# A change to a kernel

A Trainium2 kernel in raw Bass. Each change is traced through the code before it is run; then its result is given, and at the end why.

## The inputs

From the reference program:

~~~python
D_MODEL = 1024
BATCH = 1
SEQ = 512
DEPTH = 1
DEC_BATCH = 8
DEC_SEQ = 8
PAST_LEN = 2048
PAGE_SIZE = 128
N_HEADS_A = 8
HEAD_DIM_A = 64
ROT_DIM = HEAD_DIM_A // 4
ROPE_THETA = 500000.0
N_HEADS_IDX = 4
IDX_DIM = 64
IDX_W_SCALE = (N_HEADS_IDX * IDX_DIM) ** -0.5
TOPK_MAX = 256
Q_BLOCK = 128
N_HEADS_B = 4
KEY_DIM_B = 128
VAL_DIM_B = 128
CHUNK_B = 16
WIDTH_A = N_HEADS_A * HEAD_DIM_A
WIDTH_B = N_HEADS_B * VAL_DIM_B
KEYW_B = N_HEADS_B * KEY_DIM_B
D_FF = ((8 * D_MODEL // 3 + 127) // 128) * 128
EPS = 1e-6
IN_SIZES = (WIDTH_A, WIDTH_A, WIDTH_A, N_HEADS_IDX * IDX_DIM, IDX_DIM, N_HEADS_IDX, KEYW_B, KEYW_B, WIDTH_B, WIDTH_B, D_MODEL, D_MODEL)
IN_OFFSETS = tuple(int(o) for o in np.cumsum(IN_SIZES)[:-1])
N_IN = int(sum(IN_SIZES))
kernel_name = 'dsa_hgrn2_gated_macaron_step'
~~~

The reference program's inputs, by name, type and shape:

~~~text
x_prompt: float32 [1, 512, 1024]
x_sample: float32 [8, 8, 1024]
cache_k: float32 [1, 160, 128, 8, 64]
cache_v: float32 [1, 160, 128, 8, 64]
cache_idx_k: float32 [1, 160, 128, 64]
state_hgrn: float32 [1, 8, 4, 128, 128]
page_table: int32 [8, 16]
ffn1_norm: float32 [1, 1024]
ffn1_w_gate: float32 [1, 1024, 2816]
ffn1_w_up: float32 [1, 1024, 2816]
ffn1_w_down: float32 [1, 2816, 1024]
mix_norm: float32 [1, 1024]
w_in: float32 [1, 1024, 5956]
q_norm: float32 [1, 64]
k_norm: float32 [1, 64]
hgrn_lb: float32 [2, 512]
hgrn_o_norm: float32 [1, 128]
w_proj_attn: float32 [1, 512, 1024]
w_proj_hgrn: float32 [1, 512, 1024]
w_out: float32 [1, 1024, 1024]
ffn2_norm: float32 [1, 1024]
ffn2_w_gate: float32 [1, 1024, 2816]
ffn2_w_up: float32 [1, 1024, 2816]
ffn2_w_down: float32 [1, 2816, 1024]
~~~

## The kernel

This version passes the check below. Parts that the changes do not touch are left out, as marked.

~~~python
from contextlib import ExitStack
import numpy as np
import concourse.bass as bass
from concourse import mybir
F32 = mybir.dt.float32
F32R = mybir.dt.float32r
BF16 = mybir.dt.bfloat16
I32 = mybir.dt.int32
ALU = mybir.AluOpType
ACT = mybir.ActivationFunctionType
AX_X = mybir.AxisListType.X
P = 128
D = 1024
SEQ = 512
NB, NQ = 8, 8
NS = NB * NQ
T = NS + SEQ
HT = T // 2
PAST, PAGE = 2048, 128
NPG = PAST // PAGE
HA, DH = 8, 64
HI, DI = 4, 64
ROT = DH // 4
HR = ROT // 2
TOPK = 256
TOPK_P = min(TOPK, SEQ // 4)
TOPK_S = min(TOPK, (PAST + NQ) // 4)
HB, KD, VD = 4, 128, 128
FF = ((8 * D // 3 + 127) // 128) * 128
EPS = 1e-6
# ... lines 31 to 38 stand in the diff
OQ, OK_, OV, OIQ, OIK, OIW, OHQ, OHF, OHI, OHG, OGA, OGB = IN_OFF[:12]
NT = 1 + SEQ // P
TILE_AT = [0] + [NS + P * i for i in range(SEQ // P)]
IDX_SCALE = float((HI * DI) ** -0.5)
UNIT = 16 * P
N_IDX = HI * DI + DI + HI
NRAW = 3
BLOCK = 4 * P
RAWB, HIB, SUMB, LANDS = 12, 8, 6, 6
PRODUCTS = (("A", 0, 0, 0), ("S", 0, 1, 4), ("A", 1, 2, 2), ("S", 1, 0, 5), ("A", 3, 3, 7), ("S", 3, 1, 3), ("S", 2, 0, 6))
def ffn_order():
    order = []
    for g, n in enumerate(GROUPS):
        done = 0
        for j in range(n):
            order.append(("gu", FIRST[g] + j))
            upto = DC * (j + 1) // n if g else 0
            order += [("down", DC * (g - 1) + c) for c in range(done, upto)]
            done = upto
    return order + [("down", DC * (len(GROUPS) - 1) + c) for c in range(DC)]
def gate_quarter(n):
    return (3, 2, 0, 1)[n // 2]
def weight_units(w):
# ... lines 62 to 64 left out
    def ffn(f):
        gate, up, down = f"ffn{f}_w_gate", f"ffn{f}_w_up", f"ffn{f}_w_down"
        for what, i in ffn_order():
            if what == "gu":
                at = i * P
                units.append((f"gu{f}", i, 2 * DC * P,
                              [(0, DC, P, cols(gate, (0, D), at, P)), (DC * P, DC, P, cols(up, (0, D), at, P))]))
            else:
                g, c = divmod(i, DC)
                rows = (FIRST[g] * P, (FIRST[g] + GROUPS[g]) * P)
                units.append((f"down{f}", i, GROUPS[g] * P, [(0, GROUPS[g], P, cols(down, rows, c * P, P))]))
    def w_in(kind, i, at, n):
        units.append((kind, i, DC * n, [(0, DC, n, cols("w_in", (0, D), at, n))]))
# ... lines 78 to 80 left out
    for i, (at, n) in enumerate(TOKEN_COLS):
# ... lines 82 to 95 left out
    for g in range(DC // 2):
        units.append(("out", g, DC * 256, [(0, DC, 256, cols("w_out", (0, D), 256 * g, 256))]))
    ffn(2)
    return units
TOKEN_COLS = [(OIQ, 256), (OIK, DI + HI), (OK_, 256), (OK_ + 256, 256), (OQ, 256), (OV, 256),
# ... lines 101 to 109 left out
C_ID, C_ONE = 0, P
C_COS = C_ONE + P
C_SIN = C_COS + NT * HR
C_OWN = C_SIN + NT * HR
# ... lines 114 to 122 left out
def constants():
# ... lines 124 to 134 left out
    own = np.kron(np.eye(NB), np.ones((NQ, NQ)))
    for at in (0, NS):
# ... lines 137 to 155 left out
def build(nc, w, out):
    units = weight_units(w)
    U = len(units)
    at_unit = {(kind, i): u for u, (kind, i, _, _) in enumerate(units)}
    def landed(u):
        return 16 * sum(len(units[v][3]) for v in range(u % LANDS, u + 1, LANDS))
    def form_of(kind, i):
        if kind[:2] == "gu" and i >= PLAIN[int(kind[2])]:
            return "S"
        return "D" if kind[:4] == "down" else "M"
# ... lines 166 to 169 left out
    for u, (kind, i, n, _) in enumerate(units):
        form = FORM[u]
        blocks = {"M": 4, "S": 7, "D": -(-n // BLOCK)}[form]
# ... lines 173 to 177 left out
        raw_owner += [u] * (2 if form == "D" else 4)
# ... lines 179 to 193 left out
        OUT_AT.append(OUT_AT[-1] + (4 if form == "S" else 1 if kind[:2] == "gu" else 0))
    SUMS_OF = {u: n // 4 for n, (u, b) in enumerate(sum_owner) if b == 1}
    ORDER = {f: [(what, i, at_unit[f"{what}{f}", i]) for what, i in ffn_order()] for f in (1, 2)}
    def next_sums(f, j):
        return at_unit[f"gu{f}", j + 1] if j + 1 < NJ and j + 1 >= PLAIN[f] else None
    sems = {}
    with ExitStack() as ctx:
# ... lines 201 to 205 left out
        def sb(name, shape, dtype=F32, at=None):
            size = int(np.prod(shape[1:])) * (2 if dtype == BF16 else 4)
            size = (size + 31) // 32 * 32
            where = place[0] if at is None else at
            if at is None:
                place[0] += size
            assert where + size <= nc.sbuf_usable_end, (name, where + size)
            return nc.alloc_sbuf_tensor_at(name, shape, dtype, offset=where), where + size
        ps = ctx.enter_context(nc.psum_tensor("ps", [P, 8, 512], F32))
        flat = ps[:, :, :].rearrange("p b n -> p (b n)")
        cst, _ = sb("cst", [P, C_END])
        lmask, _ = sb("lmask", [P, len(LEVELS) * P], I32)
        gains, _ = sb("gains", [P, 3, DC])
        gain_q, _ = sb("gain_q", [P, 2, DH])
        bound, _ = sb("bound", [P, 2, HB])
        gain_o, _ = sb("gain_o", [P, 1])
        lbs, _ = sb("lbs", [P, 2, HB])
        page_row, _ = sb("page_row", [P, PG16], I32)
        kv_row, _ = sb("kv_row", [P, PG4], I32)
        rows_b, _ = sb("rows_b", [P, 4 * P], BF16)
        ident_b, _ = sb("ident_b", [P, P], BF16)
        n_at = place[0]
        n_hi, _ = sb("n_hi", [P, DC, T], F32R)
        n_lo, _ = sb("n_lo", [P, DC, T], F32R)
        b_hi, _ = sb("b_hi", [P, DC // 2, 8, HT], F32R, at=n_at)
        raw_at = place[0]
        raw, _ = sb("raw", [P, RAWB, BLOCK])
        w_lo, _ = sb("w_lo", [P, RAWB, BLOCK], F32R, at=raw_at)
        w_hi, _ = sb("w_hi", [P, HIB, BLOCK], F32R)
        small, _ = sb("small", [P, 96])
        stat, _ = sb("stat", [P, 24])
        eps_col = small[:, 63:64]
        rms, _ = sb("rms", [P, T])
        rms_tok, _ = sb("rms_tok", [P, 2, NT])
        x_at = place[0]
        xT, _ = sb("xT", [P, DC, T])
        qT, e = sb("qT", [P, 4, T], at=x_at)
        kT, _ = sb("kT", [P, 4, T], at=e)
        free_at = place[0]
        HID = 12
        hid_hi, e = sb("hid_hi", [P, HID, T], F32R, at=free_at)
        hid_at = e
        hid_lo, e = sb("hid_lo", [P, HID, T], F32R, at=e)
        snap, e = sb("snap", [P, 3, HT], at=e)
        sg, e = sb("sg", [P, 2, T], at=e)
        hf, e = sb("hf", [P, T], at=e)
        b_at = e
        b_lo, e = sb("b_lo", [P, DC // 2, 8, HT], F32R, at=e)
        b_f, e = sb("b_f", [P, DC // 2, 8, HT], at=b_at)
        sum_at = e
        sum_f, e = sb("sum_f", [P, SUMB, BLOCK], at=e)
# ... lines 257 to 263 stand in the diff
        stage, e = sb("stage", [P, 2, NT, 256], at=free_at)
        score_s, e = sb("score_s", [P, HALF_S + NQ], at=e)
        kept_s, q_blk_at = sb("kept_s", [P, HALF_S + NQ], at=e)
        e = q_blk_at
        score_p, bias_at = sb("score_p", [P, 256 + 384 + 512], at=e)
        bias_p_at = bias_at + 4224
        bias_p, e = sb("bias_p", [P, 128 + 256 + 384 + 512], BF16, at=bias_p_at)
        iw_tok, e = sb("iw_tok", [P, NT, HI], at=e)
        oT, e = sb("oT", [P, HB, T], at=e)
        mix_at = e
        iqT, e = sb("iqT", [DI, HI, T], at=mix_at)
        ikT, e = sb("ikT", [DI, T], at=e)
        tmp, e = sb("tmp", [P, NT * 256], at=e)
        ipT, e = sb("ipT", [P, 8, 512], at=e)
        ipage, e = sb("ipage", [P, PG16, 8 * DI], at=e)
        rel, e = sb("rel", [P, 4, 512], at=e)
        pick, e = sb("pick", [NS, 2, P], at=mix_at - 4 * HB * T)
        weigh, e = sb("weigh", [P, 2, NS], at=e)
# ... lines 282 to 295 left out
        g_head, e = sb("g_head", [P, 3, HT], at=e)
# ... lines 297 to 311 left out
        g_ring, _ = sb("g_ring", [P, 2, 2 * T], at=v_at)
        g_last, _ = sb("g_last", [P, 2 * T], at=a_end)
# ... lines 314 to 319 left out
        listed, _ = sb("listed", [P, TOPK_S], at=e)
# ... lines 321 to 344 left out
        ones = cst[:, C_ONE:C_ONE + P]
# ... lines 346 to 354 left out
        def g_piece(i):
            n, at = i // 4, i % 4 * HT
            return g_head[:, i % 3, :] if i < IN_HEADS else g_out(n)[:, at:at + HT]
# ... lines 358 to 366 left out
        def bank_pair(b):
            return ps[:, b:b + 2, 0:HT]
        def raw_unit(u, of):
            r = raw_first[u] % RAWB
            return of[:, r:r + (2 if FORM[u] == "D" else 4), :].rearrange("p b n -> p (b n)")
# ... lines 372 to 383 left out
        def product_done(u, b):
            fine = {"M": 0, "S": 6, "D": -(-units[u][2] // BLOCK) - 1}[FORM[u]]
# ... lines 386 to 395 left out
        def halves(ap):
            return ap.rearrange("p (h t) -> p h t", h=2)
# ... lines 398 to 412 left out
        for i, (at, n) in enumerate(TOKEN_COLS):
            if at == OIQ:
                new = [(DI, iqT[:, h, :], slice(h * DI, (h + 1) * DI)) for h in range(HI)]
            elif at == OIK:
                new = [(DI, ikT[:, :], slice(0, DI))]
            elif at < OV:
                first = (at - (OK_ if at >= OK_ else OQ)) // P
                dst = kT if at >= OK_ else qT
                new = [(P, dst[:, first + a, :], slice(a * P, (a + 1) * P)) for a in range(2)]
# ... lines 422 to 428 left out
        def stores(i):
# ... lines 430 to 432 left out
            elif OK_ <= at < OIQ:
# ... lines 434 to 444 left out
        S = sem
        def linker(eng, name):
            chain = S(name)
            count = [0]
            def link(ins):
                count[0] += 1
                ins.then_inc(chain, 1)
                eng.wait_ge(chain, count[0])
            return link
        def rows(t):
            return NS if t == 0 else P
        def cols(t):
            return slice(TILE_AT[t], TILE_AT[t] + rows(t))
        DOWNS = DC * len(GROUPS)
        LAST = DOWNS - DC
        X_READ, X_FFN1, X_OUT = DC, DC + DOWNS, 2 * DC + DOWNS
        def down_bank(f, i):
            return 2 * (i % 2) if f == 2 and i >= LAST + 2 else 4 + 2 * (i % 2)
# ... lines 463 to 469 stand in the diff
        SCORE_AT = {2: 0, 3: 256, 4: 640}
        def index_dma(n):
            half, g, i = n // 8, n // 4 % 2, n % 4
            return 2 * (4 * g + i) + half
        @block.sync
        def _(sp):
            def load_unit(u):
                last = raw_first[u] + (1 if FORM[u] == "D" else 3) - RAWB
                if last >= 0:
                    sp.wait_ge(S("unit_done"), raw_owner[last] + 1)
                for at, k, n, src in units[u][3]:
                    if FORM[u] == "S":
                        r = (raw_first[u] + at // BLOCK) % RAWB
                        dst = raw[:, r:r + 2, :].rearrange("p b (k n) -> p (b k) n", n=n)
                    else:
                        dst = raw_unit(u, raw)[:, at:at + k * n].rearrange("p (k n) -> p k n", k=k)
                    sp.dma_start(dst, src).then_inc(S(f"w_landed{u % LANDS}"), 16)
# ... lines 487 to 502 left out
            def store_piece(i):
                sp.wait_ge(S("gate_out"), i + 1)
                at = i % 4 * HT
                sp.dma_start(g_home(i // 4)[:, at:at + HT], g_piece(i)).then_inc(S(f"head_stored{i % 3}"), 16)
            for u in range(NRAW, U):
                n = u - NRAW - at_unit["gate", 0]
# ... lines 509 to 515 left out
        def _(pool):
            pool.memset(eps_col, EPS).then_inc(S("eps_in"), 1)
            done = [0]
            def lows(last):
                while done[0] <= min(last, U - 1):
# ... lines 521 to 529 left out
                    elif FORM[u] == "D":
# ... lines 531 to 572 left out
            def attention_pages():
# ... lines 574 to 583 left out
                for n in range(UNITS_IN_HEADS, 8):
                    lows(min(at_unit["gate", n] + 2, at_unit["proj", 0]))
# ... lines 586 to 593 left out
                    for a in range(2):
                        ins = pool.tensor_tensor(part[:, a, :], part[:, a, :], rms[:, :], ALU.mult)
# ... lines 596 to 598 left out
                pool.wait_ge(S("unit_done"), at_unit["gate", 7] + 1)
# ... lines 600 to 604 left out
                for pair in range(1, 4):
# ... lines 606 to 608 left out
                    for n in range(1, 8):
# ... lines 610 to 613 left out
                        if pair == 3 and n == 3:
                            lows(at_unit["proj", 1])
                for m in range(24 - LEFT + V_RING, 32):
                    value_group(m)
                for q in (2, 3):
                    pool.wait_ge(S(f"quarter_in{q}"), X_IN[q] + 16)
                    for n in range(2):
                        for a in range(2):
                            part = gates[:, GATES_AT[q] + n, a, :]
                            ins = pool.tensor_tensor(part, part, rms[:, :], ALU.mult)
# ... lines 624 to 633 left out
            def index_pages():
                last = at_unit["gu1", NJ - 1]
# ... lines 636 to 639 left out
                for n in range(PG16):
                    lows(last + 4 + n if n < DC else at_unit["tok", (n - DC) // 4])
# ... lines 642 to 646 left out
            lows(at_unit["tok", 2])
            pool.wait_ge(S("iq_low"), 1)
            pool.dma_start(iq_s[DI:P, :, :], iq_s[0:DI, :, :]).then_inc(S("iq_both"), 16)
            def feature_scales(g):
                for r in range(3):
                    lows(at_unit["feat", 3 * g + r] + 1)
                    for a in range(2):
# ... lines 654 to 656 left out
                        pool.tensor_tensor(z, z, rms[:, :], ALU.mult).then_inc(S("feat_scaled"), 1)
# ... lines 658 to 660 left out
            lows(at_unit["gate", 0])
            def decays(g):
                for L in range(1, len(LEVELS)):
                    for a in range(2):
                        b = LEVELS[L]
                        end, mid, first, right = level_views(2 * g + a, L)
# ... lines 667 to 669 left out
                        pool.tensor_tensor(first, first, end, ALU.mult).then_inc(S(f"decayed{a}"), 1)
# ... lines 671 to 679 left out
            for g in range(2):
                decays(g)
                lows(at_unit["gate", 2 * g + 2 if g == 0 else 4])
                state_store(2 * g)
                state_store(2 * g + 1)
            lows(at_unit["gate", 5])
# ... lines 686 to 688 left out
        def _(act):
            done = [0]
            def round_next():
# ... lines 692 to 700 left out
                else:
# ... lines 702 to 704 left out
                    elif FORM[u] == "D":
# ... lines 706 to 711 left out
            def split(last):
                while done[0] < len(HI_OPS) and HI_OPS[done[0]][0] <= last:
                    round_next()
            def split_until(block):
                while done[0] < len(HI_OPS):
                    u, b = HI_OPS[done[0]]
                    if hi_first[u] + b + (3 if FORM[u] == "M" else 0) > block:
                        break
                    round_next()
            def halved(k, c):
                act.wait_ge(S("x_version"), NORM_BASE[k] + c + 1)
                act.activation(chunk_of(k, n_hi, b_hi, c), xT[:, c, :], ACT.Copy, scale=gains[:, k, c:c + 1]).then_inc(S("n_hi_done"), 1)
            def squared(k, c):
                if DC * k + c >= 2:
                    act.wait_ge(S("sq_added"), DC * k + c - 1)
                act.activation(sq[:, c % 2, :], xT[:, c, :], ACT.Square).then_inc(S("sq_done"), 1)
            def chunk(k, c):
                halved(k, c)
                squared(k, c)
            def norm(k):
# ... lines 732 to 739 stand in the diff
            def silu(G):
                act.wait_ge(S("gate_scaled1"), G + 1)
                act.activation(sg[:, G % 2, :], sg[:, G % 2, :], ACT.Silu).then_inc(S("gate_done"), 1)
            def hid_high(G):
                act.wait_ge(S("hf_done"), G + 1)
                act.activation(hid_hi[:, G % NJ % HID, :], hf[:, :], ACT.Copy).then_inc(S("hid_hi_done"), 1)
            def snapshot(u, m):
                n = SUMS_OF[u]
                act.wait_ge(S("prod_done"), PROD_AT[u] + (0, 1, 3)[m] + 1)
                if n:
                    before = sum_owner[4 * (n - 1)][0]
                    act.wait_ge(S("gu_out"), OUT_AT[before] + (1, 3, 2)[m])
                bank = gu_bank(units[u][1]) + (0, 1, 0)[m]
                act.activation(snap[:, m, :], ps[:, bank, 0:HT], ACT.Copy).then_inc(S("snapped"), 1)
            def fourth(u, G):
                act.wait_ge(S("prod_done"), PROD_AT[u] + 5)
                act.wait_ge(S("hid_done"), G)
                act.activation(hf[:, 0:HT], ps[:, gu_bank(units[u][1]) + 3, 0:HT], ACT.Copy).then_inc(S("snapped"), 1)
            def ffn(f, G0, k_next):
# ... lines 759 to 765 stand in the diff
                        snapshot(u, 1)
                        if tail is not None:
                            hid_high(tail)
                        split_until(first + 10)
                        snapshot(u, 2)
                        fourth(u, G)
                        split_until(first + 12)
                        silu(G)
                        tail = G
                    elif what == "gu":
                        if i == 0:
                            norm(0 if f == 1 else 2)
                        if tail is not None:
                            hid_high(tail)
                        if f == 1:
                            turned_sums(0, i)
                        silu(G)
                        tail = G
                    else:
                        if tail is not None:
                            hid_high(tail)
                            tail = None
                        c = i - LAST
                        if c < 0:
# ... lines 790 to 795 stand in the diff
                    chunk(k_next, DC - 1)
            def y_out(c):
                act.wait_ge(S("x_turned"), DC + c + 1)
                act.activation(yout[0:NS, 0, c * P:(c + 1) * P], ps[0:NS, 5 + 2 * (c % 2), 0:P],
                               ACT.Copy).then_inc(S("y_out_s"), 1)
                first = {3: 0, 5: 4, 7: 6}
                if c in first:
                    part = slice(first[c] * P, (c + 1) * P)
                    act.wait_ge(S("y_out_p"), c + 1)
                    act.dma_start(out[0][0].rearrange("(t p) d -> p t d", p=P)[:, :, part],
                                  yout[:, 1:NT, part]).then_inc(S("stored0"), 16)
                if c in (5, 7):
                    part = slice(0 if c == 5 else 6 * P, (c + 1) * P)
                    act.wait_ge(S("y_out_s"), c + 1)
                    act.dma_start(out[1].rearrange("b q d -> (b q) d")[:, part],
                                  yout[0:NS, 0, part]).then_inc(S("stored0"), 16)
            def token_major():
                split(at_unit["tok", 1] + 1)
                act.wait_ge(S("unit_done"), at_unit["tok", 1] + 1)
                act.wait_ge(S("inv_done"), 2)
                for i in range(2):
                    first, n = i * HI * DI, TOKEN_COLS[i][1]
                    for t in range(NT):
                        ins = act.activation(stage[:, i, t, :n], ps[:, t, first:first + n], ACT.Copy,
                                             scale=rms_tok[:, 1, t:t + 1])
                    ins.then_inc(S("stage_done"), 1)
                split(at_unit["tok", 3])
# ... lines 823 to 825 left out
                for i in range(2, NTOK):
                    u = at_unit["tok", i]
# ... lines 828 to 833 left out
                    for t in range(NT):
                        at = TOKEN_AT[i] + 256 * t
                        ins = act.activation(stage[:, i % 2, t, :n], flat[:, at:at + n], ACT.Copy, scale=rms_tok[:, 1, t:t + 1])
# ... lines 837 to 839 left out
                    split(u + 2)
# ... lines 841 to 844 left out
                    if i in NORMED:
                        act.wait_ge(S("qk_ss"), NORMED.index(i) + 1)
                        act.activation(small[:, 20:40], small[:, 0:20], ACT.Sqrt, scale=1.0 / DH,
                                       bias=eps_col).then_inc(S("qk_rms"), 1)
# ... lines 849 to 899 left out
            def features(g):
# ... lines 901 to 903 left out
                act.wait_ge(S("unit_done"), at_unit["tok", i] + 1)
# ... lines 905 to 908 left out
                for t in range(NT):
                    at = 256 * t
                    ins = act.activation(stage[:, i % 2, t, :], flat[:, at:at + 256], ACT.Copy, scale=rms_tok[:, 1, t:t + 1])
                ins.then_inc(S("stage_done"), 1)
                split(at_unit["tok", i] + 2)
                def shaped(r):
                    for a in range(2):
                        h = 2 * g + a
                        act.wait_ge(S("feat_scaled"), 6 * g + 2 * r + a + 1)
                        if r == 0:
                            act.activation(decay[:, h, :], key[:, h, :], ACT.Sigmoid)
                            ins = act.activation(key[:, h, :], key[:, h, :], ACT.Sigmoid, scale=-1.0)
# ... lines 921 to 924 left out
                for r in range(3):
                    u = at_unit["feat", 3 * g + r]
# ... lines 927 to 929 left out
                    for a in range(2):
                        act.activation(halves((key, query, out_gate)[r][:, 2 * g + a, :]), bank_pair(4 * ((r + 1) % 2) + 2 * a),
                                       ACT.Copy).then_inc(S("feat_raw"), 1)
                    split(u + 2)
                    shaped(r)
            def gate_out(i):
                n = i // 4
                if i % 4 == 3:
                    act.wait_ge(S("unit_done"), at_unit["gate", n] + 1)
# ... lines 939 to 942 left out
                elif n == 6:
                    act.wait_ge(S("gate_stored0"), 16)
                bank = head_bank(i) if i < IN_HEADS else 6 if i == IN_HEADS else 7
                act.activation(g_piece(i), ps[:, bank, 0:HT], ACT.Copy).then_inc(S("gate_out"), 1)
                if i % 4 == 3:
                    split(at_unit["gate", n] + 2)
# ... lines 949 to 957 left out
            def own_values(h):
# ... lines 959 to 963 left out
                for b in range(NB):
                    ins = act.activation(v_own[:, a, b, :], stage[0:NS, g, 0, a * VD:(a + 1) * VD], ACT.Copy,
                                         scale=cst[0:NS, C_OWN + NQ * b:C_OWN + NQ * b + 1])
# ... lines 967 to 994 left out
            def output_norm():
                act.wait_ge(S("o_sq_used"), HB)
                act.activation(halves(o_rms[:, :]), bank_pair(0), ACT.Sqrt, scale=1.0 / VD,
                               bias=eps_col).then_inc(S("o_rms_done"), 1)
            def prompt_attention():
# ... lines 1000 to 1007 left out
                for m in range(STEPS):
# ... lines 1009 to 1015 left out
                    for e in range(2):
                        ins = act.activation(prob_p[:, e, :width], ps[:, 2 * (m % 2) + e, :width], ACT.Exp, scale=DH ** -0.5,
                                             bias=stat[:, st + 2 + e:st + 3 + e], accum_out=stat[:, st + 4 + e:st + 5 + e])
# ... lines 1019 to 1032 left out
            def sample_attention():
# ... lines 1034 to 1039 left out
                def probabilities(pair):
# ... lines 1041 to 1043 left out
                    for half in range(2):
                        part = slice(HALF_S * half, HALF_S * half + HALF_S)
                        act.activation(prob[:, part], flat[:, part], ACT.Exp, scale=DH ** -0.5, bias=stat[:, 9:10],
                                       accum_out=stat[:, 10 + half:11 + half]).then_inc(S(f"sp_exp{half}"), 1)
                    act.activation(prob[:, PAST:], ps[:, 6, 0:NS], ACT.Exp, scale=DH ** -0.5, bias=stat[:, 9:10],
# ... lines 1049 to 1066 left out
                    for g in range(8 * pair + 2, min(8 * pair + 10, 32)):
                        keys(g)
                probabilities(3)
                turned(3)
            def projections():
                for g in range(DC // 2):
                    split(at_unit["proj", g] + 1)
                    act.wait_ge(S(f"quarter_in{g}"), X_IN[g] + 16)
                    if g >= 2:
                        act.wait_ge(S("gate_scaled"), 8 - UNITS_IN_HEADS + g - 1)
                    part = gates[:, GATES_AT[g]:GATES_AT[g] + 2, :, :]
                    act.activation(part, part, ACT.Sigmoid).then_inc(S("gates_done"), 1)
                for g in range(DC // 2):
                    split(at_unit["out", g] + 1)
                    if g:
                        chunk(2, 2 * g - 2)
                        chunk(2, 2 * g - 1)
# ... lines 1084 to 1089 stand in the diff
            for c in range(DC):
                halved(0, c)
                if c == 4:
                    split(0)
            split(1)
            for c in range(DC):
                squared(0, c)
            split(2)
            ffn(1, 0, 1)
            act.wait_ge(S("bound_in"), 1)
            act.activation(bound[:, :, :], bound[:, :, :], ACT.Sigmoid).then_inc(S("bound_done"), 1)
            act.wait_ge(S("x_version"), X_FFN1)
            act.dma_start(scratch_x, xT[:, :, :].rearrange("p c t -> p (c t)")).then_inc(S("x_moved"), 16)
            split(at_unit["tok", 0] + 1)
            norm(1)
            token_major()
            stored_out(NTOK - 1)
# ... lines 1107 to 1110 left out
            split(at_unit["feat", 5] + 2)
# ... lines 1112 to 1136 left out
        def _(dve):
# ... lines 1138 to 1155 left out
            def sq_add(k, c):
                n = DC * k + c
                sqsum = sqsums[k]
                dve.wait_ge(S("sq_done"), n + 1)
                if c == 0:
                    dve.tensor_copy(sqsum[:, :], sq[:, 0, :]).then_inc(S("sq_added"), 1)
                else:
                    dve.wait_ge(S("sq_added"), n)
                    dve.tensor_tensor(sqsum[:, :], sqsum[:, :], sq[:, c % 2, :], ALU.add).then_inc(S("sq_added"), 1)
            def norm(k):
                dve.wait_ge(S("rms_done"), k + 1)
                if k == 1:
                    dve.reciprocal(rms_tok[:, 1, :], rms_tok[:, 0, :])
                dve.reciprocal(rms[:, :], rms[:, :]).then_inc(S("inv_done"), 1)
                dve.wait_ge(S("inv_done"), k + 1)
            def x_sums(k, i):
                even, odd = gains[:, k, 2 * i:2 * i + 1], gains[:, k, 2 * i + 1:2 * i + 2]
                x1, x2 = halves(xT[:, 2 * i, :]), halves(xT[:, 2 * i + 1, :])
# ... lines 1174 to 1179 left out
            def x_sums_low(k, i):
                dve.wait_ge(S("x_summed"), DC // 2 * (k // 2) + i + 1)
                dve.wait_ge(S("x_sum_hi"), DC // 2 * (k // 2) + i + 1)
                dve.tensor_tensor(b_lo[:, i, 4:8, :], b_f[:, i, 4:8, :], b_hi[:, i, 4:8, :].bitcast(F32),
                                  ALU.subtract).then_inc(S("x_sum_done"), 1)
# ... lines 1185 to 1222 left out
            def plain_out(u, j, G, between):
                bank = gu_bank(j)
                dve.wait_ge(S("unit_done"), u + 1)
                row = halves(rms[:, :])
                if G:
                    dve.wait_ge(S("hid_done"), G)
                dve.tensor_tensor(halves(sg[:, G % 2, :]), bank_pair(bank), row, ALU.mult).then_inc(S("gate_scaled1"), 1)
                dve.tensor_tensor(halves(hf[:, :]), bank_pair(bank + 2), row, ALU.mult).then_inc(S("gu_out"), 1)
# ... lines 1231 to 1233 left out
            def sums_out(u, j, G, between):
                bank, n = gu_bank(j), SUMS_OF[u]
                gate, up = halves(sg[:, G % 2, :]), halves(hf[:, :])
                dve.wait_ge(S("snapped"), 4 * n + 1)
                dve.wait_ge(S("prod_done"), PROD_AT[u] + 3)
                dve.tensor_tensor(gate[:, 0, :], snap[:, 0, :], ps[:, bank + 2, 0:HT], ALU.add).then_inc(S("gu_out"), 1)
# ... lines 1240 to 1242 left out
                dve.tensor_tensor(gate[:, 1, :], snap[:, 2, :], ps[:, bank + 1, 0:HT], ALU.add).then_inc(S("gu_out"), 1)
                dve.wait_ge(S("gu_out"), OUT_AT[u] + 2)
                dve.tensor_tensor(sg[:, G % 2, :], sg[:, G % 2, :], rms[:, :], ALU.mult).then_inc(S("gate_scaled1"), 1)
                dve.wait_ge(S("hid_done"), G)
                dve.wait_ge(S("unit_done"), u + 1)
                dve.tensor_tensor(up[:, 1, :], snap[:, 1, :], ps[:, bank, 0:HT], ALU.add).then_inc(S("gu_out"), 1)
                dve.tensor_tensor(up[:, 0, :], up[:, 0, :], ps[:, bank, 0:HT], ALU.add).then_inc(S("gu_out"), 1)
                dve.wait_ge(S("gu_out"), OUT_AT[u + 1])
                link(dve.tensor_tensor(hf[:, :], hf[:, :], rms[:, :], ALU.mult))
# ... lines 1252 to 1256 left out
            def ffn(f, G0, x0, k_next):
                tail = None
                for what, i, u in ORDER[f]:
                    G, first = G0 + i, hi_first[u]
                    if what == "gu":
                        ahead = next_sums(f, i)
                        if FORM[u] == "S":
                            sums_low(first + 6)
                            if ahead is not None:
                                weight_sums(ahead, (0, 1))
                            if tail is not None:
                                hid_low(tail)
                            def between():
                                if ahead is not None:
                                    weight_sums(ahead, (2, 3))
                                sums_low(first + 10)
                            sums_out(u, i, G, between)
                        else:
                            if ahead is not None:
                                weight_sums(ahead, (0, 1, 2, 3))
                            if tail is not None:
                                hid_low(tail)
                            if f == 1:
                                x_sums(0, i)
                            if i == 0:
# ... lines 1282 to 1289 stand in the diff
                            plain_out(u, i, G, between)
                        tail = G
                        if f == 1 and i == 0:
                            small_tables()
                        continue
                    sums_low(first + 7)
                    if tail is not None:
                        hid_low(tail)
                        tail = None
                    c = i % DC
                    dve.wait_ge(S("unit_done"), u + 1)
                    if i >= DC:
                        dve.wait_ge(S("x_version"), x0 + i - DC + 1)
                    dve.scalar_tensor_tensor(halves(xT[:, c, :]), bank_pair(down_bank(f, i)), 0.5,
                                             halves(xT[:, c, :]), ALU.mult, ALU.add).then_inc(S("x_version"), 1)
                    if i >= LAST and k_next is not None:
                        dve.wait_ge(S("x_version"), x0 + i + 1)
                        low(k_next, c)
                        sq_add(k_next, c)
                    if f == 2 and i > LAST:
# ... lines 1310 to 1322 left out
            def token_major():
                for i, (at, n) in enumerate(TOKEN_COLS):
# ... lines 1325 to 1334 left out
                    elif at == OIK:
# ... lines 1336 to 1338 left out
                    elif at < OV:
# ... lines 1340 to 1471 left out
            def heads(g):
# ... lines 1473 to 1520 left out
                for a in range(2):
# ... lines 1522 to 1540 left out
                    elif g == 1:
# ... lines 1542 to 1558 left out
            def o_scale(h):
                dve.wait_ge(S("o_spread"), h + 1)
                dve.wait_ge(S("o_gated"), h + 1)
                dve.tensor_tensor(halves(oT[:, h, :]), halves(oT[:, h, :]), bank_pair(6), ALU.mult).then_inc(S("o_scaled"), 1)
# ... lines 1563 to 1619 left out
            def sample_attention():
# ... lines 1621 to 1627 left out
                def maxima_of(pair, at, first, banks):
                    dve.wait_ge(S("kp_used"), 8 * pair + 2 * (first + banks))
                    if pair:
                        dve.wait_ge(S("att_exp"), STEPS + pair)
                    link(dve.tensor_reduce(stat[:, at:at + 1], flat[:, 512 * first:512 * (first + banks)], AX_X, ALU.max))
# ... lines 1633 to 1676 left out
                def keys_of(pair, first):
                    for g in range(first, min(8 * pair + 9, 32)):
# ... lines 1679 to 1712 left out
            def projections():
                for c in range(DC):
# ... lines 1715 to 1718 left out
                    else:
                        dve.wait_ge(S("unit_done"), at_unit["proj", g] + 1)
# ... lines 1721 to 1723 left out
                    dve.tensor_tensor(halves(part_a[:, :]), halves(gates[:, at, a, :]), bank_pair(4 + 2 * a), ALU.mult)
                    link(dve.tensor_tensor(halves(part_b[:, :]), halves(gates[:, at + 1, a, :]), bank_pair(2 * a), ALU.mult))
# ... lines 1726 to 1730 left out
                for c in range(DC):
# ... lines 1732 to 1734 left out
                    else:
                        dve.wait_ge(S("unit_done"), at_unit["out", g] + 1)
                    dve.tensor_tensor(halves(xT[:, c, :]), halves(xT[:, c, :]), bank_pair(4 * (g % 2) + 2 * a),
# ... lines 1738 to 1741 left out
                    if a:
                        if g:
                            x_sums_low(2, g - 1)
# ... lines 1745 to 1756 left out
            norm(1)
# ... lines 1758 to 1772 left out
        def _(pe):
# ... lines 1774 to 1777 left out
            def product(dst, hi, lo, x_hi, x_lo, first, last):
                pe.matmul(dst, hi, x_lo, start=first, stop=False)
                pe.matmul(dst, lo, x_hi, start=False, stop=False)
                return pe.matmul(dst, hi, x_hi, start=False, stop=last)
            def x_in():
                pe.wait_ge(S("cst_in"), 16)
                for c in range(DC):
                    if c % 2 == 0:
                        pe.wait_ge(S(f"quarter_in{c // 2}"), X_IN[c // 2])
                    if c >= 4:
                        pe.wait_ge(S("x_version"), c - 3)
                    for t in range(NT):
                        dst = ps[:, 2 * (c % 4) + 1, 0:NS] if t == 0 else ps[:, 2 * (c % 4), P * (t - 1):P * t]
                        ins = pe.transpose(dst, xin[0:rows(t), t, c * P:(c + 1) * P], ident[0:rows(t), 0:rows(t)])
                    ins.then_inc(S("x_turned"), 1)
            def norm(k):
                sqsum = sqsums[k]
                pe.wait_ge(S("sq_added"), DC * (k + 1))
                if k == 1:
# ... lines 1797 to 1804 stand in the diff
                pe.wait_ge(S("x_version"), X_READ)
                hi, lo = hi_unit(u), raw_unit(u, w_lo)
                for turn, (weight, x) in enumerate(((hi, b_hi), (hi, b_lo), (lo, b_hi))):
                    if turn == 2:
                        pe.wait_ge(S("w_lo_done"), LO_AT[u, 0])
                    for k in range(DC):
                        if turn < 2:
                            pe.wait_ge(S("n_hi_done" if turn == 0 else "n_done"), k + 1)
                        for m in range(2):
                            at = (m * DC + k) * P
                            for t in range(2):
                                ins = pe.matmul(ps[:, 2 * m + t, 0:HT], weight[:, at:at + P], x_half(x, k, t),
                                                start=turn == 0 and k == 0, stop=turn == 2 and k == DC - 1)
                ins.then_inc(S("unit_done"), 1)
            def second_unit(hi, lo):
                norm(0)
                for m in (1, 0):
                    if m == 0:
                        pe.wait_ge(S("rms_done"), 1)
                    for k in range(DC):
                        at = (m * DC + k) * P
                        for t in range(2):
                            ins = product(ps[:, 4 + 2 * m + t, 0:HT], hi[:, at:at + P], lo[:, at:at + P],
# ... lines 1828 to 1830 left out
            def y_turn(c):
                pe.wait_ge(S("x_version"), X_OUT + LAST + c + 1)
# ... lines 1833 to 1839 left out
            def seven(u, bank):
                n = SUMS_OF[u]
                for b, (kind, m, to, slot) in enumerate(PRODUCTS):
# ... lines 1843 to 1855 left out
                        pe.wait_ge(S("snapped"), 4 * n + 3)
                    for i in range(DC // 2):
                        dst = ps[:, bank + to, 0:HT]
                        x_hi, x_lo = b_hi[:, i, slot, :], b_lo[:, i, slot, :]
                        begin, end = b in (0, 1, 2, 4) and i == 0, i == DC // 2 - 1
                        pe.matmul(dst, hi[:, i * P:(i + 1) * P], x_lo, start=begin, stop=False, skip_group_check=True)
                        pe.matmul(dst, lo[:, i, :], x_hi, start=False, stop=False, skip_group_check=True)
                        ins = pe.matmul(dst, hi[:, i * P:(i + 1) * P], x_hi, start=False, stop=end, skip_group_check=True)
                    ins.then_inc(S("unit_done" if b == 6 else "prod_done"), 1)
            def ffn(f, G0, x0):
                for what, i, u in ORDER[f]:
                    if what == "gu":
                        if f == 1 and i == 0:
                            first_unit(u)
                            continue
                        if f == 1 and i == 1:
                            second_unit(*unit(u))
# ... lines 1873 to 1881 stand in the diff
                            if i == PLAIN[f]:
                                pe.wait_ge(S("x_sum_done"), DC // 2 * f)
                            seven(u, gu_bank(i))
                            continue
                        hi, lo = unit(u)
                        for k in range(DC):
                            if f == 2 and i == 0:
                                if k == DC - 1:
                                    norm(2)
                                pe.wait_ge(S("n_done"), DC * 2 + k + 1)
                            for m in range(2):
                                at = (m * DC + k) * P
                                for t in range(2):
                                    ins = product(ps[:, gu_bank(i) + 2 * m + t, 0:HT], hi[:, at:at + P], lo[:, at:at + P],
                                                  x_half(b_hi, k, t), x_half(b_lo, k, t), k == 0, k == DC - 1)
                        ins.then_inc(S("unit_done"), 1)
                        continue
                    g, c = divmod(i, DC)
                    if c == 0:
                        pe.wait_ge(S("hid_done"), G0 + FIRST[g] + GROUPS[g])
                    if i < 2:
                        pe.wait_ge(S("gu_out"), OUT_AT[at_unit[f"gu{f}", GROUPS[0] - 1] + 1])
                    elif f == 2 and LAST + 2 <= i < LAST + 4:
                        pe.wait_ge(S("gu_out"), OUT_AT[at_unit[f"gu{f}", NJ - 1] + 1])
                    else:
                        pe.wait_ge(S("x_version"), x0 + i - 1)
                    lo = raw_unit(u, w_lo)
                    for k in range(GROUPS[g]):
                        b, part = k // 4, slice(k % 4 * P, k % 4 * P + P)
                        if k % 4 == 0:
                            pe.wait_ge(S("w_hi_done"), HI_AT[u, b])
                            pe.wait_ge(S("w_lo_done"), LO_AT[u, b])
                        slot = (FIRST[g] + k) % HID
                        for t in range(2):
                            ins = product(ps[:, down_bank(f, i) + t, 0:HT], hi_block(u, b)[:, part], lo[:, k * P:(k + 1) * P],
                                          hid_hi[:, slot, t * HT:(t + 1) * HT], hid_lo[:, slot, t * HT:(t + 1) * HT],
                                          k == 0, k == GROUPS[g] - 1)
                        if k == 3 and GROUPS[g] > 4:
                            ins.then_inc(S("prod_done"), 1)
                    ins.then_inc(S("unit_done"), 1)
                    if f == 2 and i > LAST:
# ... lines 1923 to 1931 left out
            def index_unit(half):
                hi, lo = unit(at_unit["tok", half])
# ... lines 1934 to 1944 left out
                if half == 0:
                    norm(1)
                ins.then_inc(S("unit_done"), 1)
            def turn(i):
                for m in TURNS_OF[i] if i >= 0 else []:
# ... lines 1950 to 1953 left out
                    elif m >= 2:
# ... lines 1955 to 1959 left out
            def token_major():
# ... lines 1961 to 1963 left out
                for i in range(2, NTOK):
                    if i == 2:
                        pe.wait_ge(S("rms_done"), 2)
# ... lines 1967 to 1974 left out
                    tokens_unit(i, at_unit["tok", i], TOKEN_COLS[i][1], TOKEN_AT[i])
# ... lines 1976 to 1982 left out
                    elif i < NTOK - 1:
# ... lines 1984 to 2050 left out
            def features(g):
# ... lines 2052 to 2056 left out
                tokens_unit(i, at_unit["tok", i], 256, 0)
                if g == 0:
                    turn(NTOK - 2)
                for r in range(3):
                    u = at_unit["feat", 3 * g + r]
# ... lines 2062 to 2071 left out
                    for a in range(2):
                        for k in range(DC):
                            at = k * 256 + a * P
                            for t in range(2):
                                ins = product(ps[:, 4 * ((r + 1) % 2) + 2 * a + t, 0:HT], hi[:, at:at + P], lo[:, at:at + P],
                                              n_hi[:, k, t * HT:(t + 1) * HT], n_lo[:, k, t * HT:(t + 1) * HT],
                                              k == 0, k == DC - 1)
                    ins.then_inc(S("unit_done"), 1)
            def gate_piece(i, part):
                n, a, t = i // 4, i // 2 % 2, i % 2
                hi, lo = unit(at_unit["gate", n])
# ... lines 2083 to 2086 left out
                for k in range(DC // 2 * part[0], DC // 2 * part[-1] + DC // 2):
                    at = k * 256 + a * P
                    ins = product(ps[:, bank, 0:HT], hi[:, at:at + P], lo[:, at:at + P],
                                  n_hi[:, k, t * HT:(t + 1) * HT], n_lo[:, k, t * HT:(t + 1) * HT],
# ... lines 2091 to 2168 left out
            def output_norm():
                pe.wait_ge(S("o_out"), HB - 1)
                pe.wait_ge(S("gate_out"), IN_HEADS)
                for h in range(HB):
                    pe.wait_ge(S("o_sq_done"), h + 1)
                    for t in range(2):
                        ins = pe.matmul(ps[32 * h:32 * h + 32, t, 0:HT], ones[:, 0:32],
                                        query[:, h, t * HT:(t + 1) * HT], start=True, stop=True)
                    ins.then_inc(S("o_sq_used"), 1)
            def o_spread(h):
# ... lines 2179 to 2181 left out
                for t in range(2):
                    ins = pe.matmul(ps[:, 6 + t, 0:HT], ones[32 * h:32 * h + 1, :],
                                    o_rms[32 * h:32 * h + 1, t * HT:(t + 1) * HT], start=True, stop=True)
# ... lines 2185 to 2360 left out
            def projections():
                for g in range(DC // 2):
                    hi, lo = unit(at_unit["proj", g])
                    def part(m, a):
                        x_hi, x_lo = ((a_hi, a_lo), (o_hi, o_lo))[m]
                        for k in range(4):
                            at = (4 * m + k) * 256 + a * P
                            for t in range(2):
                                ins = product(ps[:, 4 * (1 - m) + 2 * a + t, 0:HT], hi[:, at:at + P], lo[:, at:at + P],
                                              x_hi[:, k, t * HT:(t + 1) * HT], x_lo[:, k, t * HT:(t + 1) * HT],
# ... lines 2371 to 2382 left out
                for g in range(DC // 2):
                    hi, lo = unit(at_unit["out", g])
                    for a in range(2):
                        if g == 0:
                            pe.wait_ge(S("merged"), DC - 1 if a == 0 else DC)
                        elif g >= 2:
                            pe.wait_ge(S("x_version"), X_FFN1 + 2 * (g - 2) + a + 1)
                        for k in range(DC):
# ... lines 2391 to 2393 left out
                            for t in range(2):
                                ins = product(ps[:, 4 * (g % 2) + 2 * a + t, 0:HT], hi[:, at:at + P], lo[:, at:at + P],
                                              m_hi[:, k, t * HT:(t + 1) * HT], m_lo[:, k, t * HT:(t + 1) * HT],
# ... lines 2397 to 2411 left out
_OUTS = [(1, SEQ, D), (NB, NQ, D), (1, 1, SEQ, HA, DH), (1, 1, SEQ, HA, DH), (1, 1, SEQ, DI), (1, 1, HB, KD, VD),
# ... lines 2413 to 2440 left out
~~~

## The check

Each version is built for the chip and then run in the instruction-level simulator with its race detector on. The run must end, and the outputs must be finite and agree with the reference within bounds. A version can fail by a data race, a semaphore race, a deadlock, NaN or inf, wrong values, a read of memory that it has not written, or a refusal by the build. The simulator fills memory that was never written with NaN and refuses most reads of bytes that still belong to an earlier tile.

## Change 1, to the kernel above

~~~diff
--- before.py
+++ after.py
@@ -31,8 +31,8 @@
 THETA = 500000.0
 DC = D // P
 NJ = FF // P
-GROUPS = (6, 6, 6, 4)
-FIRST = (0, 6, 12, 18)
+GROUPS = (4, 6, 6, 6)
+FIRST = (0, 4, 10, 16)
 PLAIN = {1: 4, 2: 2}
 IN_SIZES = (512, 512, 512, HI * DI, DI, HI, 512, 512, 512, 512, D, D)
 IN_OFF = [0] + [int(o) for o in np.cumsum(IN_SIZES)]
@@ -257,7 +257,7 @@
         sum_lo, e = sb("sum_lo", [P, SUMB, BLOCK], F32R, at=sum_at)
         sq, _ = sb("sq", [P, 2, T], at=hid_at + 10 * 4 * T)
         sqsum_0, _ = sb("sqsum_0", [P, T], at=hid_at + 9 * 4 * T)
-        sqsum_1, _ = sb("sqsum_1", [P, T], at=hid_at + 5 * 4 * T)
+        sqsum_1, _ = sb("sqsum_1", [P, T], at=hid_at + 3 * 4 * T)
         sqsums = (sqsum_0, sqsum_1, sqsum_0)
         yout, _ = sb("yout", [P, NT, D], at=b_at)
         xin, _ = sb("xin", [P, NT, D], at=free_at)
@@ -463,7 +463,7 @@
         def gu_bank(j):
             return 4 * (j % 2) if j < GROUPS[0] else 0
         NORM_BASE = [0, X_FFN1 - DC, X_OUT - DC]
-        SS_BANK = [4, 6, 4]
+        SS_THIRD = T // 3
         N_POOL = w["cache_idx_k"].shape[0]
         SMALL_IN = 16 * 8
         X_IN = (32, 16, 16, 16)
@@ -732,8 +732,11 @@
                 act.wait_ge(S("ss_done"), k + 1)
                 if k == 1:
                     act.activation(rms_tok[:, 0, :], ps[:, 7, 400:400 + NT], ACT.Sqrt, scale=1.0 / D, bias=eps_col)
-                act.activation(halves(rms[:, :]), bank_pair(SS_BANK[k]), ACT.Sqrt, scale=1.0 / D,
-                               bias=eps_col).then_inc(S("rms_done"), 1)
+                    act.activation(halves(rms[:, :]), bank_pair(6), ACT.Sqrt, scale=1.0 / D,
+                                   bias=eps_col).then_inc(S("rms_done"), 1)
+                else:
+                    act.activation(rms[:, :].rearrange("p (m t) -> p m t", m=3), ps[:, 4:7, HT:HT + SS_THIRD], ACT.Sqrt,
+                                   scale=1.0 / D, bias=eps_col).then_inc(S("rms_done"), 1)
             def turned_sums(k, i):
                 act.wait_ge(S("x_summed"), DC // 2 * (k // 2) + i + 1)
                 act.activation(b_hi[:, i, 4:8, :], b_f[:, i, 4:8, :], ACT.Copy).then_inc(S("x_sum_hi"), 1)
@@ -759,7 +762,8 @@
                 tail = None
                 for what, i, u in ORDER[f]:
                     G, first = G0 + i, hi_first[u]
-                    split_until(first + 7)
+                    if what == "gu" or i < LAST:
+                        split_until(first + 7)
                     if what == "gu" and FORM[u] == "S":
                         snapshot(u, 0)
                         split_until(first + 8)
@@ -790,6 +794,8 @@
                             split_until(first + 8)
                         if c >= 1 and k_next is not None:
                             chunk(k_next, c - 1)
+                        if c >= 0:
+                            split_until(first + 7)
                         if f == 2 and c >= 2:
                             y_out(c - 2)
                 if k_next is not None:
@@ -1084,6 +1090,7 @@
                         turned_sums(2, g - 1)
                 chunk(2, DC - 2)
                 chunk(2, DC - 1)
+                split(at_unit["gu2", 1])
                 turned_sums(2, DC // 2 - 1)
             act.wait_ge(S("eps_in"), 1)
             act.wait_ge(S("gains_in"), 16)
@@ -1282,8 +1289,10 @@
                                 norm(0 if f == 1 else 2)
                             if ahead is not None:
                                 sums_low(first + 7)
+                            if f == 1 and i == DC // 2 - 1:
+                                x_sums_low(0, i)
                             def between():
-                                if f == 1:
+                                if f == 1 and i < DC // 2 - 1:
                                     x_sums_low(0, i)
                                 elif i == 0:
                                     x_sums_low(2, DC // 2 - 1)
@@ -1797,8 +1806,12 @@
                     for t in range(NT):
                         at = slice(TILE_AT[t], TILE_AT[t] + P)
                         pe.matmul(ps[:, 7, 400 + t:401 + t], sqsum[:, at], ones[:, 0:1], start=True, stop=True)
-                for h in range(2):
-                    ins = pe.matmul(ps[:, SS_BANK[k] + h, 0:HT], ones, sqsum[:, h * HT:(h + 1) * HT], start=True, stop=True)
+                    for h in range(2):
+                        ins = pe.matmul(ps[:, 6 + h, 0:HT], ones, sqsum[:, h * HT:(h + 1) * HT], start=True, stop=True)
+                else:
+                    for m in range(3):
+                        ins = pe.matmul(ps[:, 4 + m, HT:HT + SS_THIRD], ones, sqsum[:, m * SS_THIRD:(m + 1) * SS_THIRD],
+                                        start=True, stop=True)
                 ins.then_inc(S("ss_done"), 1)
             def first_unit(u):
                 pe.wait_ge(S("w_hi_done"), HI_AT[u, 0])
@@ -1873,9 +1886,7 @@
                             continue
                         if i == 0:
                             pe.wait_ge(S("x_version"), X_FFN1 + 6)
-                        elif i == 1:
-                            pe.wait_ge(S("rms_done"), 3)
-                        else:
+                        elif i > 1:
                             before = at_unit[f"gu{f}", i - 2 if i <= GROUPS[0] else i - 1]
                             pe.wait_ge(S("gu_out"), OUT_AT[before + 1])
                         if FORM[u] == "S":
~~~

### Trace

1. The diff, in order.
 - GROUPS/FIRST become (4,6,6,6)/(0,4,10,16). This touches unit order, `gu_bank`, `hid` slots and D unit sizes.
 - `sqsum_1` moves from `hid_lo` slot 5 to slot 3.
 - SS_BANK is replaced by SS_THIRD = 576//3 = 192.
 - ACT `norm`: k = 1 reads banks 6,7. k = 0,2 read `ps[:, 4:7, 288:480]`, banks 4,5,6.
 - ACT `ffn`: `split_until(first + 7)` moves behind `chunk` for downs with i >= LAST.
 - ACT `projections`: adds `split(at_unit["gu2", 1])`.
 - DVE `ffn`: `x_sums_low(0, 3)` moves before `plain_out`.
 - PE `norm`: three matmuls for k = 0,2.
 - PE `ffn`: the `rms_done` >= 3 wait for gu2 unit 1 is removed.

2. Groups. NJ = 22 and the new sum is 4+6+6+6 = 22. The order is gu 0..3, then gu 4 with down 0, gu 5 with down 1, gu 6 with downs 2,3, and so on, finally downs 24..31. DOWNS stays 32 and LAST stays 24.
 Hidden slots modulo 12: group 0 takes 0-3, group 1 takes 4-9, group 2 takes 10,11,0-3, group 3 takes 4-9.
 Could gu 12 overwrite slot 0 while group 0's downs read it? Downs 0..7 are issued before gu 10, and matmuls start and complete in program order. The product of gu 12 feeds `hf` and only then `hid_hi`, so the reads come first. The same holds for gu 16 over slot 4: group 1's downs end after gu 15.

3. Banks of the gate/up units. `gu_bank` gives 0,4,0,4 for j = 0..3 and 0 afterwards. Gu 4 waits for `gu_out` of gu 2 (`i - 2 if i <= GROUPS[0]`), the last user of banks 0-3. Gu 5 waits for gu 4. Downs 0 and 1 wait for gu 3's `gu_out`, the last user of banks 4-7. All closed.
 In group 0 the units are now 512 wide: one block, no `prod_done` because `GROUPS[g] > 4` is false, and `fine` in `product_done` is 0. Group 3 becomes 768 wide: two blocks and one `prod_done`, `fine` = 1. Those counts agree.

4. `sqsum_1` at slot 3. It is written by `sq_add(1, c)` while downs 24..31 read slots 4-9. Slot 3 last held j = 15, in group 2, whose last reader is down 23. DVE waits on `unit_done` of down 24 before its first write, so the read is ordered. `sq` covers slots 10,11, last read in group 2; ACT reaches it after `x_version` of down 24. `sqsum_0` at slot 9 is live only for norms 0 and 2, outside the hidden use.
 In the mixer layout slot 3 is free_at + 34560..36864, inside `oT` (29984..39200 with HALF_S = 1024), which gets head outputs later. `pick` and `weigh` end at 31520. What the left-out placements put beyond that is not printed.

5. ACT order at the last downs. At i = 23, `split_until(first + 7)` already covers units 24, 25 and 26, two blocks each. At c = 1, `chunk(k, 0)` needs down 24, whose weights are rounded; then the split runs on to unit 28. At c = 2 the wait is for down 25, also rounded. No circle forms.

6. `split(at_unit["gu2", 1])`. The ring has 8 blocks; out 3, gu2 0 and gu2 1 take four each, so gu2 1 needs out 3 finished. `chunk(2, DC - 1)` just before it waits for the last `x_version`, which follows out 3. Raw needs 12 blocks and RAWB is 12. Then `turned_sums(2, 3)` waits on `x_summed`, and DVE meets the matching `x_sum_hi` wait inside gu2 0. No circle.

7. `x_sums_low(0, 3)` before `plain_out`. It waits for `x_sum_hi` 4. ACT at gu1 3 does `hid_high(2)` (needs `hf_done` 3, from the previous `plain_out`), then `turned_sums(0, 3)` (needs `x_summed` 4, issued by DVE just before), and only then `silu(3)`. ACT does not need `gate_scaled1` 4 first, so no deadlock. `between` for i = 3 does nothing in this place, so the low part runs once.

8. Norm operands. Output [128, 192] per bank at columns 288..479 lies within 512. ACT reads [128, 3, 192] and writes `rms` as 3 x 192 = 576. Flat order m*192+t matches the `sqsum` slices. Values and shapes are legal. `start=True` clears bits over whole banks 4-6, but at norm 0 the open group is none, and at norm 2 the open accumulation is gu2 0 in banks 0-3. So no sum is lost.

9. Norm 0 against the second unit. PE runs `norm(0)`, raising `ss_done` with the third matmul, then enters `for m in (1, 0)`. The wait `rms_done` 1 stands only under `if m == 0`. For m = 1 the destinations are `ps[:, 4 + 2 * m + t, 0:HT]`, banks 6 and 7, issued at once.
 Meanwhile ACT waits on `ss_done` 1 and reads `ps[:, 4:7, HT:HT + SS_THIRD]`, which includes bank 6 on all quadrants. Is there an order between that read and the bank 6 writes? `rms_done` comes after the read, and PE waits for it only after the whole m = 1 pass. Nothing printed orders them. Before the change the statistics lay in banks 4,5, and taking m = 1 first kept PE clear of them.
 The bytes differ (0..287 against 288..479). The Trainium skill's PSUM page states that a TensorE write and a ScalarE read on one bank and quadrant collide even at disjoint columns, and that guarding must be by bank and quadrant, not by address.

10. Norm 2 against gu2 unit 1. The removed branch was `pe.wait_ge(S("rms_done"), 3)`. PE now writes banks 4-7 at columns 0..287 after the remaining products of gu2 0, while ACT may still read banks 4-6. It is a second unordered bank pair, though the last k of gu2 0 (12 matmuls) leaves time in between. Other uses of banks 4-6 are ordered: out 3's reads of them precede `sq_added` 24 through `x_version`.

11. Weighing. Groups, slots, ring orders and the moved sums close. The arithmetic of the thirds is right, so wrong values would come only from the collision itself. The earliest fault is bank 6 in norm 0: PE starts m = 1 straight after `ss_done`, exactly when ACT begins its read. Next is banks 4-6 at gu2 1. Column-disjoint bytes leave some room for a check that looks at addresses only, but by bank the conflict is unordered. The forecast is a data race in the form of a PSUM bank conflict.

Verdict before the run: it fails with a data race (chance of passing: 42 in 100).

### Result

The version failed with a data race.

~~~text
PsumBankConflict: PSUM bank conflict (core 0): Activation READ(ps) and the earlier PE WRITE(ps) both use PSUM bank 6, partitions 0-31, and nothing orders them: the earlier instruction is PE instruction #158 and engine Activation is only synchronized with PE instructions through #139.
Prior Instruction I-8602 :  PE Matmult out=[dt.float32@ps_set+3072:[[4096, 128], [1, 288]]] in=[dt.float32r@b_lo_78_set+2880:[[9216, 128], [1, 288]], dt.float32r@w_hi_65_set+3456:[[4096, 128], [1, 128]]] start_tensor_calc=False stop_tensor_calc=False tile_size=(128, 128) tile_position=(0, 0) 
Current Instruction I-1839 : ACT Activation wait:S[ss_done]>=1 out=[dt.float32@rms_68_set:[[576, 128], [1, 576]]] in=[dt.float32@ps_set+2336:[[4096, 128], [512, 3], [1, 192]], dt.float32@small_66_set+63:[[96, 128], [1, 1]], 0.0009765625, 0] func=ActivationFunctionType.Sqrt  update:S[rms_done]++1
~~~

## Trying a fix

Step 9 found it: `ps_set+3072` is the m = 1 pass in bank 6, and `ps_set+2336` is `norm(0)` reading banks 4-6. PE needs `rms_done` 1 before that pass. Step 10's twin at gu2 unit 1 needs its removed `rms_done` 3 wait, so that line is restored.

~~~diff
--- before.py
+++ after.py
@@ -1832,7 +1832,6 @@
             def second_unit(hi, lo):
                 norm(0)
+                pe.wait_ge(S("rms_done"), 1)
                 for m in (1, 0):
-                    if m == 0:
-                        pe.wait_ge(S("rms_done"), 1)
                     for k in range(DC):
                         at = (m * DC + k) * P
@@ -1887,5 +1886,7 @@
                         if i == 0:
                             pe.wait_ge(S("x_version"), X_FFN1 + 6)
-                        elif i > 1:
+                        elif i == 1:
+                            pe.wait_ge(S("rms_done"), 3)
+                        else:
                             before = at_unit[f"gu{f}", i - 2 if i <= GROUPS[0] else i - 1]
                             pe.wait_ge(S("gu_out"), OUT_AT[before + 1])
~~~

Both waits put every PE write to banks 4-7 after the ACT read of the statistics. No circle arises: `rms_done` 1 was already awaited before the second unit's `unit_done`, and `rms_done` 3 needs only `ss_done` 3, raised inside gu2 0. Semaphore counts and space stay as they are. The remaining risk is a second fault that the first hid, in the new groups, the moved `sqsum_1` or the left-out lines. Chance of passing: 83 in 100.

The patched version passed the check.

The run confirms that both waits together pass; neither was tested alone, and the patched version was not run on a chip. The patch cures the fault but gives up the overlap of the m = 1 pass with ACT's read; its bank 7 half needed no wait. "every PE write to banks 4-7" is too wide: the statistics matmuls precede the read. "needs only `ss_done` 3" omits ACT's earlier `turned_sums(2, 3)` wait.

## Why change 1 failed

The deciding rule is the one on the Trainium skill's PSUM page: a TensorE write and a ScalarE read collide by bank and quadrant, disjoint columns included. Before the change `SS_BANK[0]` was 4, so ACT read banks 4 and 5, which m = 1 avoids and m = 0 enters after its wait; at gu2 unit 1 the `rms_done` 3 wait protected the read. A chip would be harmed wherever the two overlap in time; not run.

The trace in hindsight. The forecast was right. Step 9 decided it: "`rms_done` comes after the read, and PE waits for it only after the whole m = 1 pass", with bank 6 as the shared bank. Step 10's second conflict, gu2 unit 1 in banks 4 to 7 against the norm 2 read, is unreported because the run stopped earlier; the patched version restores its wait, so no run shows it alone. That version keeps the new groups, `sqsum_1` slot, thirds, splits and early `x_sums_low`, and the check found no fault in them. That includes the placements in left-out lines that step 4 could not follow. Step 11's doubt about an address-only check is settled: the checker goes by bank.

To carry over. When a change moves a PSUM result to other banks, even into unused columns, compare every bank and quadrant that the reader touches with those that the next TensorE products write before they wait for that read. If the new banks hold an open accumulation, check also where a `start=True` falls in it.
